# A change to a kernel

A Trainium2 kernel in Tile. Each change is traced through the code before it is run; then its result is given, and at the end why.

## The inputs

From the reference program:

~~~python
D_MODEL = 1024
BATCH = 1
SEQ = 256
DEPTH = 2
D_FF = 2816
MLA_HEADS = 8
Q_LORA = 256
KV_LORA = 128
QK_NOPE = 64
QK_ROPE = 32
V_HEAD = 64
QK_HEAD = QK_NOPE + QK_ROPE
MLA_WIDTH = MLA_HEADS * V_HEAD
ROPE_THETA = 10000.0
Q_BLOCK = 128
POOL_WINDOWS = (2, 4, 8, 16)
POOL_GROUPS = len(POOL_WINDOWS)
POOL_WIDTH = D_MODEL - MLA_WIDTH
POOL_GROUP_DIM = POOL_WIDTH // POOL_GROUPS
EVEN_IN = Q_LORA + KV_LORA + QK_ROPE + POOL_WIDTH
CHUNK = 128
SG_GROUPS = 4
SG_WIDTH = D_MODEL
SG_GROUP_DIM = SG_WIDTH // SG_GROUPS
EPS = 1e-6
N_EVEN = (DEPTH + 1) // 2
N_ODD = DEPTH // 2
MAX_POS_OFFSET = 4096
kernel_name = "hybrid_mla_pool_gmlp_macaron"
_drawn_inputs = setup_inputs
def setup_inputs(seed: int = 0) -> dict:
    key = jax.random.key(seed)
    ks = jax.random.split(key, 24)
    f32 = jnp.float32
    def nrm(k, shape, fan_in):
        return jax.random.normal(k, shape, f32) * (fan_in ** -0.5)
    def gain(k, shape):
        return 1.0 + 0.02 * jax.random.normal(k, shape, f32)
    x = jax.random.normal(ks[0], (BATCH, SEQ, D_MODEL), f32)
    offset = jax.random.randint(ks[1], (BATCH, 1), 0, MAX_POS_OFFSET, dtype=jnp.int32)
    positions = (offset + jnp.arange(SEQ, dtype=jnp.int32)[None, :]).astype(jnp.int32)
    return {
        "x": x,
        "positions": positions,
        "ffn_norm": gain(ks[2], (DEPTH, 2, D_MODEL)),
        "ffn_w_gate": nrm(ks[3], (DEPTH, 2, D_MODEL, D_FF), D_MODEL),
        "ffn_w_up": nrm(ks[4], (DEPTH, 2, D_MODEL, D_FF), D_MODEL),
        "ffn_w_down": nrm(ks[5], (DEPTH, 2, D_FF, D_MODEL), D_FF),
        "mix_norm": gain(ks[6], (DEPTH, D_MODEL)),
        "even_w_in": nrm(ks[7], (N_EVEN, D_MODEL, EVEN_IN), D_MODEL),
        "q_a_norm": gain(ks[8], (N_EVEN, Q_LORA)),
        "kv_a_norm": gain(ks[9], (N_EVEN, KV_LORA)),
        "w_uq": nrm(ks[10], (N_EVEN, Q_LORA, MLA_HEADS * QK_HEAD), Q_LORA),
        "w_ukv": nrm(ks[11], (N_EVEN, KV_LORA, MLA_HEADS * (QK_NOPE + V_HEAD)), KV_LORA),
        "q_norm": gain(ks[12], (N_EVEN, QK_HEAD)),
        "k_norm": gain(ks[13], (N_EVEN, QK_HEAD)),
        "pool_w": nrm(ks[14], (N_EVEN, POOL_GROUPS, POOL_GROUP_DIM, POOL_GROUP_DIM), POOL_GROUP_DIM),
        "pool_scale": gain(ks[15], (N_EVEN, POOL_WIDTH)),
        "even_w_out": nrm(ks[16], (N_EVEN, D_MODEL, D_MODEL), D_MODEL),
        "odd_w_in": nrm(ks[17], (N_ODD, D_MODEL, 2 * SG_WIDTH), D_MODEL),
        "sg_norm": gain(ks[18], (N_ODD, SG_WIDTH)),
        "sg_w": nrm(ks[19], (N_ODD, SG_GROUPS, CHUNK, CHUNK), CHUNK),
        "sg_b": gain(ks[20], (N_ODD, SG_GROUPS, CHUNK)),
        "odd_w_out": nrm(ks[21], (N_ODD, SG_WIDTH, D_MODEL), SG_WIDTH),
    }
def setup_inputs(seed=0):
    import zlib
    import numpy as np
    out = dict(_drawn_inputs(seed))
    spreads = {}
    factors = {'ffn_norm': 3.743,
     'mix_norm': 3.137,
     'q_a_norm': 8.0,
     'kv_a_norm': 8.0,
     'q_norm': 8.0,
     'k_norm': 8.0,
     'pool_scale': 13.556,
     'sg_norm': 44.095,
     'sg_b': 31.201}
    for name, (base, spread) in spreads.items():
        noise = np.random.default_rng([zlib.crc32(name.encode()), seed]).standard_normal(out[name].shape)
        drawn = base * np.exp(spread * noise) if base else spread * noise
        out[name] = __import__('jax').numpy.asarray(drawn.astype(out[name].dtype))
    for name, factor in factors.items():
        out[name] = (out[name] * factor).astype(out[name].dtype)
    return out
~~~

## The kernel

This version passes the check below. Parts that the changes do not touch are left out, as marked.

~~~python
from contextlib import ExitStack
import numpy as np
import concourse.bass as bass
import concourse.tile as tile
from concourse import mybir
from concourse._compat import with_exitstack
F32 = mybir.dt.float32
F32R = mybir.dt.float32r
I32 = mybir.dt.int32
AF = mybir.ActivationFunctionType
ALU = mybir.AluOpType
AX = mybir.AxisListType
P = 128
T = 256
TB = T // P
D = 1024
KD = D // P
FF = 2816
FB = 256
NB = FF // FB
H = 8
NOPE = 64
ROPE = 32
RH = ROPE // 2
QK = NOPE + ROPE
VH = 64
LAT = 416
QL = 256
KVL = 128
NG = 4
WINDOWS = (2, 4, 8, 16)
PAD = 16
CHUNK = 1024
EPS = 1e-6
NEG = -1e30
MAGIC = 12582912.0
WARM = 20
POOL_SPLITS = (9, 13, 15, 17, 18)
SPLIT = 4096.0
INV_2PI = 0.15915494309189535
PI_SAFE = 3.1415925
PAR = {}
_n = 0
for _name, _w in (("ffn", 4 * KD), ("mix", 2 * KD), ("qa", 2), ("kva", 1), ("pscale", NG),
                  ("sgn", KD), ("gq", 1), ("gk", 1)):
    PAR[_name] = _n
    _n += _w
NPAR = _n
CST = {}
_n = 0
for _name, _w in (("ident", P), ("mask", 2 * P), ("tril", P), ("invf", RH), ("invw", NG),
                  ("invc", NG * PAD)):
    CST[_name] = _n
    _n += _w
NCST = _n
def two_pi_parts():
    parts, rest = [], 2.0 * np.pi
    for _ in range(3):
        m, e = np.frexp(rest)
        part = np.ldexp(np.round(m * 2.0**12) / 2.0**12, e)
        parts.append(float(part))
        rest -= part
    parts.append(float(np.float32(rest)))
    return parts
@with_exitstack
def trunk_kernel(
    ctx: ExitStack,
    tc: tile.TileContext,
    par_x0: bass.AP,
    xT: bass.AP,
    pos: bass.AP,
    row: bass.AP,
    cst: bass.AP,
    w_gu: bass.AP,
    w_down: bass.AP,
    ew_lat: bass.AP,
    ew_p: bass.AP,
    w_uq: bass.AP,
    w_ukv: bass.AP,
    pool_w: bass.AP,
    ew_out: bass.AP,
    ow_v: bass.AP,
    ow_u: bass.AP,
    sg_w: bass.AP,
    ow_out: bass.AP,
    outT: bass.AP,
):
    nc = tc.nc
    PSUM = bass.MemoryType.PSUM
    const = ctx.enter_context(tc.tile_pool(name="const", bufs=1))
    wpool = ctx.enter_context(tc.tile_pool(name="weights", bufs=1))
    xpool = ctx.enter_context(tc.tile_pool(name="acts", bufs=1))
    spool = ctx.enter_context(tc.tile_pool(name="small", bufs=2))
    psum = ctx.enter_context(tc.tile_pool(name="psum", bufs=4, space=PSUM))
    ctx.enter_context(tc.manual_schedule())
    uid = [0]
    def nm(s):
        uid[0] += 1
        return f"{s}_{uid[0]}"
    def acc_bank():
        return psum.tile([P, 512], F32, tag="acc", name=nm("acc"))
    def rot_bank():
        return psum.tile([P, 512], F32, tag="rot", name=nm("rot"))
    def small(shape, tag, bufs=2):
        return spool.tile(shape, F32, tag=tag, name=nm(tag), bufs=bufs)
    def ffn_chunks(li):
        gu = [[w_gu[li, b, c] for c in range(4)] for b in range(NB)]
        dn = [w_down[li, b, :, :, h * 512 : (h + 1) * 512].rearrange("j p n -> p j n")
              for h in range(2) for b in range(NB)]
        return sum(gu, []) + dn
    even_in = [ew_lat[c] for c in range(4)] + [ew_p[0, 0], ew_p[0, 1], w_ukv, w_uq[0], w_uq[1],
                                               ew_p[1, 0], ew_p[1, 1]]
    even_out = [ew_out[k] for k in (7, 6, 5, 4, 0, 1, 2, 3)]
    odd_in = [ow_v[k] for k in range(KD)] + [ow_u[c, kh] for c in range(4) for kh in range(2)]
    odd_out = [ow_out[2 * j : 2 * j + 2, :, h * 512 : (h + 1) * 512].rearrange("k p n -> p k n")
               for h in range(2) for j in range(KD // 2)]
    chunks = (ffn_chunks(0) + even_in + even_out + ffn_chunks(1)
              + ffn_chunks(2) + odd_in + odd_out + ffn_chunks(3))
    shared = {len(ffn_chunks(0)) + i for i in POOL_SPLITS}
    RAW = 5
    PAIRS = 6
    LOOK = 3
    HEAD = 4
    st = {"dma": 0, "hi": 0, "split": 0, "use": 0}
    raws, pairs, open_ = {}, {}, {}
    def emit_dma():
        i = st["dma"]
        st["dma"] += 1
        n = int(np.prod(chunks[i].shape[1:]))
        r = wpool.tile([P, CHUNK], F32, tag="raw", name=f"raw_{i}", bufs=RAW)
        raws[i] = (r, n)
        if i >= HEAD:
            dst = r[:, :n]
            if len(chunks[i].shape) == 3:
                dst = dst.rearrange("p (k n) -> p k n", k=chunks[i].shape[1])
            nc.sync.dma_start(dst, chunks[i])
    def emit_hi():
        i = st["hi"]
        st["hi"] += 1
        r, n = raws.pop(i)
        hi = wpool.tile([P, CHUNK], F32R, tag="whi", name=f"whi_{i}", bufs=PAIRS)
        lo = wpool.tile([P, CHUNK], F32R, tag="wlo", name=f"wlo_{i}", bufs=PAIRS)
        pairs[i] = (hi, lo)
        open_[i] = (r, hi, lo, n)
        if i >= HEAD:
            nc.scalar.copy(hi[:, :n], r[:, :n])
    def emit_split():
        i = st["split"]
        st["split"] += 1
        r, hi, lo, n = open_.pop(i)
        if i >= HEAD:
            eng = nc.gpsimd if i in shared else nc.vector
            eng.tensor_sub(lo[:, :n], r[:, :n], hi[:, :n].bitcast(F32))
        return r, hi, lo
    def split(r, hi, lo, cs, eng):
        nc.scalar.copy(hi[:, cs], r[:, cs])
        eng.tensor_sub(lo[:, cs], r[:, cs], hi[:, cs].bitcast(F32))
    def advance(to_split, cap=None):
        def loads():
            while st["dma"] < min(st["split"] + RAW, len(chunks)):
                emit_dma()
        while st["split"] < min(to_split, len(chunks)):
            loads()
            while st["hi"] < min(max(st["split"] + 2, HEAD), cap or len(chunks), len(chunks)):
                emit_hi()
            emit_split()
        loads()
    def next_chunk(k, look=LOOK, cap=None):
        i = st["use"]
        st["use"] += 1
        advance(i + 1 + look, cap)
        hi, lo = pairs.pop(i)
        n = int(np.prod(chunks[i].shape[1:]))
        return tuple(t[:, :n].rearrange("p (k n) -> p k n", k=k) for t in (hi, lo))
    def next_chunks(n, k):
        cap = st["use"] + PAIRS
        return [next_chunk(k, min(LOOK, PAIRS - 1 - i), cap) for i in range(n)]
    def mm3(out, wh, wl, xh, xl, start, stop):
        nc.tensor.matmul(out, wl, xh, start=start, stop=False, skip_group_check=True)
        nc.tensor.matmul(out, wh, xl, start=False, stop=False, skip_group_check=True)
        nc.tensor.matmul(out, wh, xh, start=False, stop=stop, skip_group_check=True)
    def mm2(bank, wh, wl, x, start, stop):
        nc.tensor.matmul(bank[:, 0:T], wl, x[:, 1, :], start=start, stop=False, skip_group_check=True)
        nc.tensor.matmul(bank, wh, x.rearrange("p s t -> p (s t)"), start=False, stop=stop,
                         skip_group_check=True)
    par_h = const.tile([P, NPAR + KD * T], F32, name="par_h")
    par_sb = par_h[:, 0:NPAR]
    hT = par_h[:, NPAR:].rearrange("p (k t) -> p k t", k=KD)
    cst_sb = const.tile([P, NCST], F32, name="cst_sb")
    def pcol(name, i, n=1):
        o = PAR[name] + i
        return par_sb[:, o : o + n]
    def cview(name, n):
        return cst_sb[:, CST[name] : CST[name] + n]
    ident = cview("ident", P)
    ones = const.tile([P, P], F32, name="ones")
    nc.gpsimd.memset(ones, 1.0)
    ones_r = const.tile([P, P], F32R, name="ones_r")
    nc.gpsimd.tensor_copy(ones_r, ones)
    cmean = const.tile([P, 3], F32, name="cmean")
    for i, n in enumerate((D, QL, KVL)):
        nc.gpsimd.memset(cmean[:, i : i + 1], 1.0 / n)
    mhalf = const.tile([P, 16], F32, name="mhalf")
    nc.gpsimd.memset(mhalf, -0.5)
    warm = const.tile([P, 2], F32, name="warm")
    nc.gpsimd.tensor_tensor(warm[:, 1:2], ones[:, 0:1], mhalf[:, 0:1], op=ALU.pow)
    def preload(func):
        nc.scalar.activation(warm[:, 0:1], ones[:, 0:1], func)
    def rsqrt(out, x, n):
        nc.gpsimd.tensor_tensor(out, x, mhalf[:, :n], op=ALU.pow)
    class Norm:
        pass
    def norm_begin(gname, goff):
        s = Norm()
        s.gname, s.goff = gname, goff
        s.x = xpool.tile([P, KD, 2, T], F32R, tag="x", name=nm("x"), bufs=2)
        s.xl, s.xh = s.x[:, :, 0, :], s.x[:, :, 1, :]
        s.sum = None
        return s
    def norm_hi(s, k):
        nc.scalar.activation(s.xh[:, k, :], hT[:, k, :], AF.Copy, scale=pcol(s.gname, s.goff + k))
    def norm_lo(s, k):
        nc.vector.scalar_tensor_tensor(s.xl[:, k, :], hT[:, k, :], pcol(s.gname, s.goff + k),
                                       s.xh[:, k, :].bitcast(F32), op0=ALU.mult, op1=ALU.subtract)
    def norm_sq(s, k, eng=nc.gpsimd):
        sq = small([P, T], "sq", bufs=3)
        nc.scalar.activation(sq, hT[:, k, :], AF.Square)
        if s.sum is None:
            s.sum = sq
        else:
            t = small([P, T], "sqsum", bufs=3)
            eng.tensor_add(t, s.sum, sq)
            s.sum = t
    def norm_sum(s, bank):
# ... lines 235 to 242 left out
        rh = spool.tile([P, TB], F32R, tag="r_hi", name=nm("r_hi"), bufs=2)
# ... lines 244 to 246 left out
        s.dg = spool.tile([P, 2, T], F32R, tag="diag", name=nm("diag"), bufs=1)
# ... lines 248 to 251 left out
    def norm_row(s, half=False, bank=None):
        bc = (s.bank if bank is None else bank)[:, T : 2 * T]
        for tb in range(TB):
            ts = slice(tb * P, (tb + 1) * P)
# ... lines 256 to 265 left out
    def bank3(b):
        return b.rearrange("p (m t) -> p m t", m=2)
    def residual(accs, m):
        nc.vector.tensor_add(hT[:, m, :], bank3(accs[m // 2])[:, m % 2, :], hT[:, m, :])
    def add_halves(out, tmp, banks):
        for i, bank in enumerate(banks):
            nc.scalar.copy(tmp[:, i, :], bank[:, 0:T])
        for i, bank in enumerate(banks):
            nc.vector.tensor_add(out[:, i, :], bank[:, T:], tmp[:, i, :])
    def add_bank(bank, m):
        for half in (bank[:, T:], bank[:, 0:T]):
            nc.vector.tensor_add(hT[:, m, :], half, hT[:, m, :])
    def finisher(add, nxt):
        def step(m):
            if m < KD:
                add(m)
                norm_hi(nxt, m)
            if m > 0:
                norm_lo(nxt, m - 1)
                norm_sq(nxt, m - 1)
        return step
    def finish(add, nxt):
        step = finisher(add, nxt)
        for m in range(KD + 1):
            step(m)
    def out_tile(accs, m, w, a, first, last):
        ms = slice(m * P, (m + 1) * P)
        mm3(bank3(accs[m // 2])[:, m % 2, :], w[0][:, 0, ms], w[1][:, 0, ms], a[0], a[1],
            start=first and m % 2 == 0, stop=last)
    def ffn(s, nxt_args, sets, first=False):
        with tc.tile_pool(name=nm("ffn"), bufs=2) as fp:
            def gate_up(b, hooks={}):
                banks = [sets[b % 2]() for _ in range(4)]
                kk = 2
                for c in range(KD // kk):
                    if c in hooks:
                        hooks[c]()
                    wh, wl = next_chunk(kk)
                    for kc in range(kk):
                        k = c * kk + kc
                        for i, bank in enumerate(banks):
                            ms = slice(i * P, (i + 1) * P)
                            mm2(bank, wh[:, kc, ms], wl[:, kc, ms], s.x[:, k], k == 0, k == KD - 1)
                return banks
            def evacuate(banks):
                gu = fp.tile([P, 4, T], F32, tag="gu", name=nm("gu"))
                a = fp.tile([P, 4, T], F32, tag="a", name=nm("a"), bufs=1)
                add_halves(gu, a, banks)
                return gu
            pp = fp.tile([P, 2 * NB, 2, T], F32R, tag="pp", name=nm("pp"), bufs=1)
            def epilogue(b, gu):
                bc = lambda r: r.unsqueeze(1).to_broadcast([P, 2, T])
                t, p = gu[:, 0:2, :], gu[:, 2:4, :]
                nc.vector.tensor_mul(t, t, bc(s.rb))
                nc.scalar.activation(t, t, AF.Silu)
                nc.vector.tensor_mul(p, p, bc(s.rbh))
                nc.vector.tensor_mul(p, p, t)
                out = pp[:, 2 * b : 2 * b + 2]
                nc.scalar.copy(out[:, :, 1, :], p)
                nc.vector.tensor_sub(out[:, :, 0, :], p, out[:, :, 1, :].bitcast(F32))
            held = {}
            def late(b):
                epilogue(b, held.pop(b))
            def mid():
                norm_row(s, half=True, bank=sets[1]() if first else None)
                late(0)
            def squares(ks):
                for k in ks:
                    norm_sq(s, k, nc.vector)
            if first:
# ... lines 336 to 338 left out
                for b in range(3, NB):
                    hooks[b] = {1: lambda b=b: late(b - 2)}
            else:
                hooks = {1: {0: lambda: norm_sum(s, sets[0]()), 2: mid}}
            for b in range(NB):
                held[b] = evacuate(gate_up(b, hooks.get(b, {})))
                if b > 0 and not first:
                    late(b)
                if first and b == 3:
                    early_loads()
            nxt = norm_begin(*nxt_args) if nxt_args else None
            K = 2 * NB
            banks = {}
            def down(k, m, w, last=K - 1):
                ms = slice((m % 4) * P, (m % 4 + 1) * P)
                mm2(banks[m], w[0][:, k % 2, ms], w[1][:, k % 2, ms], pp[:, k], k == 0, k == last)
            def end_tile(m, w):
                for k in range(K - 6, K - 3):
                    down(k, m, w[(k - K + 6) // 2], K - 4)
                add_bank(banks[m], m)
                end = sets[1]()[:, 0:T]
                ms = slice((m % 4) * P, (m % 4 + 1) * P)
                for k in range(K - 3, K):
                    wh, wl = w[(k - K + 6) // 2]
                    mm3(end, wh[:, k % 2, ms], wl[:, k % 2, ms], pp[:, k, 1, :], pp[:, k, 0, :],
                        k == K - 3, k == K - 1)
                nc.vector.tensor_add(hT[:, m, :], end, hT[:, m, :])
                nc.sync.dma_start(outT[m], hT[:, m, :])
            def add(m):
                add_bank(banks[m], m)
                if nxt is None:
                    nc.sync.dma_start(outT[m], hT[:, m, :])
            step = finisher(add, nxt) if nxt is not None else (lambda m: add(m) if m < KD else None)
            for hf in range(2):
                ms = range(4 * hf, 4 * hf + 4)
                for m in ms:
                    banks[m] = sets[1 - hf]()
                for b in range(NB - 3 * hf):
                    w = next_chunk(2)
                    for j in range(2):
                        for m in ms:
                            down(2 * b + j, m, w)
                    if hf == 1 and b < 4:
                        step(b)
                    if first and hf == 0 and b in (1, 3):
                        late(NB - 2 + b // 2)
                    if first and hf == 0 and b == 5:
                        rope_tables()
            ws = next_chunks(3, 2)
            for m in range(4, KD):
                if nxt is None and m == KD - 1:
                    end_tile(m, ws)
                    break
# ... lines 392 to 396 left out
    row_sb = const.tile([P, 2 * ROPE + NG * P], F32, name="row_sb")
    rope_q = const.tile([P, 2, TB, ROPE], F32, name="rope_q")
    rope_k = const.tile([P, 2, TB, ROPE], F32, name="rope_k")
    def rope_tables():
        pi = small([P, TB], "posi", bufs=1)
        nc.vector.tensor_copy(pi, pi_i)
        W = TB * RH
        ang = const.tile([P, 2, TB, RH], F32, name="ang")
# ... lines 405 to 408 left out
        n = const.tile([P, 2, TB, RH], F32, name="turns")
        nh = const.tile([P, 2, TB, RH], F32, name="turns_h")
        tmp = const.tile([P, 2, TB, RH], F32, name="turns_t")
# ... lines 412 to 420 left out
        for c in two_pi_parts():
            for part in (nh, n):
                y = const.tile([P, 2, TB, RH], F32, tag="ang_y", name=nm("ang_y"), bufs=2)
# ... lines 424 to 438 left out
    pool_w_sb = const.tile([P, NG, P], F32, name="pool_w_sb")
    sg_w_sb = const.tile([P, NG, P], F32, name="sg_w_sb")
    pi_i = const.tile([P, TB], I32, name="pos_i")
    def early_loads():
        for dst, src in ((row_sb, row), (pi_i, pos), (pool_w_sb, pool_w),
                         (sg_w_sb, sg_w)):
            nc.sync.dma_start(dst, src)
        nc.gpsimd.tensor_mul(sg_w_sb, sg_w_sb, cview("tril", P).unsqueeze(1).to_broadcast([P, NG, P]))
    def even_mixer(s, nxt_args):
        with tc.tile_pool(name="even", bufs=1) as ep:
            def et(shape, tag, dt=F32, bufs=1):
                return ep.tile(shape, dt, tag=tag, name=nm(tag), bufs=bufs)
# ... lines 451 to 453 left out
            for t in (padb, sA, sB):
                nc.gpsimd.memset(t[:, :, 0:PAD], 0.0)
            lat_ps = [rot_bank(), rot_bank()]
            for c in range(4):
                wh, wl = next_chunk(2)
                for kc in range(2):
                    k = 2 * c + kc
                    for tb in range(TB):
                        ts = slice(tb * P, (tb + 1) * P)
                        mm3(lat_ps[tb][:, 0:LAT], s.xh[:, k, ts], s.xl[:, k, ts], wh[:, kc, :],
                            wl[:, kc, :], start=k == 0, stop=k == KD - 1)
            norm_sum(s, acc_bank())
            r1 = s.r
            lat = et([P, TB, LAT], "lat")
# ... lines 468 to 496 left out
            def pool_in(c, mid=None, look=LOOK):
                bank = rot_bank()
                p_ps[c] = bank
                for kh in range(2):
                    if kh == 1 and mid is not None:
                        mid()
                    wh, wl = next_chunk(4, look)
                    for k4 in range(4):
                        k = kh * 4 + k4
                        for m in range(2):
                            ms = slice(m * P, (m + 1) * P)
                            mm3(bank3(bank)[:, m, :], wh[:, k4, ms], wl[:, k4, ms], s.xh[:, k, :],
                                s.xl[:, k, :], start=k == 0 and m == 0, stop=k == KD - 1)
            ckvh, ckvl = et([P, T], "ckvh", F32R), et([P, T], "ckvl", F32R)
            cqh, cql = et([P, 2, T], "cqh", F32R), et([P, 2, T], "cql", F32R)
            def turn_lat():
                ckvT, cqT = rot_bank(), rot_bank()
                for tb in range(TB):
                    ts = slice(tb * P, (tb + 1) * P)
# ... lines 516 to 536 left out
            def pool_scaled(c):
                nc.vector.tensor_mul(padb[:, 2 * c : 2 * c + 2, PAD:], bank3(p_ps[c]),
                                     s.rb.unsqueeze(1).to_broadcast([P, 2, T]))
            def window_sums(gs, eng):
                a, b = gs[0], gs[-1] + 1
                src, steps = padb, NG - a
                for i in range(steps):
                    dst, sh = (sA, sB)[i % 2], WINDOWS[i] // 2
                    n = min(b, NG - i)
                    eng.tensor_add(dst[:, a:n, PAD:], src[:, a:n, PAD:],
                                   src[:, a:n, PAD - sh : PAD + T - sh])
                    if NG - 1 - i in gs:
                        wsum[NG - 1 - i] = dst[:, NG - 1 - i, PAD:]
                    src = dst
                    yield
            def window_edges(gs, eng):
                for g in gs:
                    i = NG - 1 - g
                    eng.tensor_mul(edge[:, g, :], wsum[g][:, 0:PAD],
                                   cview("invc", NG * PAD)[:, i * PAD : (i + 1) * PAD])
            def window_means(gs):
                for g in gs:
                    i = NG - 1 - g
                    nc.vector.scalar_tensor_tensor(wsum[g], wsum[g], 1.0 / WINDOWS[i], padb[:, g, PAD:],
                                                   op0=ALU.mult, op1=ALU.subtract)
            def window_starts(gs, eng):
                for g in gs:
                    eng.tensor_sub(wsum[g][:, 0:PAD], edge[:, g, :], padb[:, g, PAD : 2 * PAD])
            q_ps, kv_ps = {}, {}
            ukvh, ukvl = next_chunk(1, 2)
            for tb in range(TB):
                ts = slice(tb * P, (tb + 1) * P)
                for hf in range(2):
                    bank = acc_bank()
                    kv_ps[tb, hf] = bank
                    cs = slice(hf * 512, (hf + 1) * 512)
# ... lines 573 to 580 left out
            def k_stats(tb):
                sqk = et([P, H, QK], "sq", bufs=2)[:, :, 0:NOPE]
                for hf in range(2):
                    src = kv_ps[tb, hf].rearrange("p (h e) -> p h e", h=4)
                    nc.scalar.activation(sqk[:, 4 * hf : 4 * hf + 4, :], src[:, :, 0:NOPE], AF.Square)
                nc.vector.tensor_reduce(ssk[tb], sqk, axis=AX.X, op=ALU.add)
                nc.vector.tensor_scalar(ssk[tb], ssk[tb], rqk2[:, 1, tb : tb + 1], sspe[:, tb : tb + 1],
                                        op0=ALU.mult, op1=ALU.add)
            def k_pow(tb):
                rsqrt(rkh[tb], ssk[tb], H)
            def k_scale(tb):
                ka, kb = small([P, H], "ka"), small([P, H], "kb")
                nc.vector.tensor_scalar(kb, rkh[tb], r1[:, tb : tb + 1], None, op0=ALU.mult)
                nc.vector.tensor_scalar(ka, rkh[tb], rqk[:, 1, tb : tb + 1], None, op0=ALU.mult)
                kn = et([P, H, QK], "knat", bufs=2)
                nats["k", tb] = kn
                nats["kb", tb] = kb
                for hf in range(2):
                    src = kv_ps[tb, hf].rearrange("p (h e) -> p h e", h=4)
                    nc.vector.tensor_mul(kn[:, 4 * hf : 4 * hf + 4, 0:NOPE], src[:, :, 0:NOPE],
                                         ka[:, 4 * hf : 4 * hf + 4].unsqueeze(2).to_broadcast([P, 4, NOPE]))
            def k_pe(tb):
                nc.gpsimd.tensor_mul(nats["k", tb][:, :, NOPE:],
                                     kro[:, tb, :].unsqueeze(1).to_broadcast([P, H, ROPE]),
                                     nats["kb", tb].unsqueeze(2).to_broadcast([P, H, ROPE]))
            def v_out(tb):
                for hf in range(2):
                    src = kv_ps[tb, hf].rearrange("p (h e) -> p h e", h=4)
                    nc.scalar.activation(v_sb[:, tb, 4 * hf : 4 * hf + 4, :], src[:, :, NOPE:],
                                         AF.Copy, scale=rqk[:, 1, tb : tb + 1])
            def q_out(tb):
                qn = et([P, H, QK], "qnat", bufs=2)
                nats["q", tb] = qn
                for hf in range(2):
                    src = q_ps[tb, hf][:, 0 : 4 * QK].rearrange("p (h e) -> p h e", h=4)
                    nc.scalar.copy(qn[:, 4 * hf : 4 * hf + 4, :], src)
            def q_rope(tb):
                qr = nats["q", tb][:, :, NOPE:QK]
                cb = lambda i, a, b: rope_q[:, i, tb, a:b].unsqueeze(1).to_broadcast([P, H, b - a])
                t1 = et([P, H, ROPE], "qro_1")
                t2 = et([P, H, ROPE], "qro_2")
                nc.gpsimd.tensor_mul(t2[:, :, 0:RH], qr[:, :, RH:ROPE], cb(1, 0, RH))
                nc.gpsimd.tensor_mul(t2[:, :, RH:ROPE], qr[:, :, 0:RH], cb(1, RH, ROPE))
                nc.gpsimd.tensor_mul(t1, qr, cb(0, 0, ROPE))
                nc.gpsimd.tensor_add(qr, t1, t2)
            def q_squares(tb):
                sqq = et([P, H, QK], "sq", bufs=2)
                nats["sq", tb] = sqq
                nc.scalar.activation(sqq, nats["q", tb], AF.Square)
            def q_sum(tb):
                nc.vector.tensor_reduce(ssq[tb], nats["sq", tb], axis=AX.X, op=ALU.add)
                nc.vector.tensor_scalar(ssq[tb], ssq[tb], rqk2[:, 0, tb : tb + 1], EPS, op0=ALU.mult,
                                        op1=ALU.add)
            def q_scale(tb):
                rsqrt(rqh[:, tb, :], ssq[tb], H)
                nc.gpsimd.tensor_scalar(rqh[:, tb, :], rqh[:, tb, :], rqk[:, 0, tb : tb + 1],
                                        float(QK) ** -0.5, op0=ALU.mult, op1=ALU.mult)
# ... lines 638 to 650 left out
            window_means((0, 1))
            uq = [next_chunk(1, 1), next_chunk(1, 1)]
            for tb in range(TB):
                ts = slice(tb * P, (tb + 1) * P)
                for hf in range(2):
                    bank = rot_bank()
                    q_ps[tb, hf] = bank
                    cs = slice(hf * 4 * QK, (hf + 1) * 4 * QK)
# ... lines 659 to 677 left out
            comb = xpool.tile([P, KD, 2, T], F32R, tag="x", name="comb", bufs=2)
            cl, ch = comb[:, :, 0, :], comb[:, :, 1, :]
            def pool_mix(c, bank):
                todo = [(2 * c + m, KD - 1 - 2 * c - m, bank3(bank)[:, m, :]) for m in range(2)]
                for g, k, dst in todo:
                    nc.tensor.matmul(dst, pool_w_sb[:, NG - 1 - g, :], wsum[g], start=True, stop=True)
                for g, k, src in todo:
                    nc.scalar.activation(ch[:, k, :], src, AF.Copy, scale=pcol("pscale", NG - 1 - g))
                for g, k, src in todo:
                    nc.vector.scalar_tensor_tensor(cl[:, k, :], src, pcol("pscale", NG - 1 - g),
                                                   ch[:, k, :].bitcast(F32), op0=ALU.mult,
                                                   op1=ALU.subtract)
            mix_ps = acc_bank()
            accs = [acc_bank() for _ in range(4)]
            nxt = norm_begin(*nxt_args)
            todo = []
            look_of = {7: 1, 6: 1, 5: 2, 4: 3, 0: 3, 1: 3, 2: 4, 3: 3}
            def queue(k):
                w = []
                for m in range(KD):
                    todo.append((k, m, w))
            def fill(n):
                for _ in range(min(n, len(todo))):
                    k, m, w = todo.pop(0)
                    if not w:
                        w.append(next_chunk(1, look_of[k]))
                    out_tile(accs, m, w[0], (ch[:, k, :], cl[:, k, :]), k == 7, k == 3)
            for k in (7, 6, 5, 4):
                queue(k)
            def turn_qk(tb):
                for name, dst, gain in (("q", qT, "gq"), ("k", kT, "gk")):
                    for hf in range(2):
                        bank = rot_bank()
                        for h4 in range(4):
                            nc.tensor.transpose(bank[0:QK, h4 * P : (h4 + 1) * P],
                                                nats[name, tb][:, 4 * hf + h4, :], ident)
                        d = dst[0:QK, 4 * hf : 4 * hf + 4, tb * P : (tb + 1) * P]
                        b4 = bank[0:QK].rearrange("p (h t) -> p h t", h=4)
                        g = pcol(gain, 0)[0:QK]
                        if hf == 0:
                            nc.scalar.activation(d, b4, AF.Copy, scale=g)
                        else:
                            nc.vector.tensor_scalar(d, b4, g, None, op0=ALU.mult)
            pool_mix(0, mix_ps)
            turn_qk(0)
            q_sum(1)
            q_scale(1)
            fill(2)
            turn_qk(1)
            advance(st["use"] + 1)
            fill(6)
            mask = cview("mask", 2 * P)
            soft, tr, on = {}, {}, {}
            def scores(h):
                if h >= H:
                    return
                bank = rot_bank()
                nc.tensor.matmul(bank[:, 0:P], qT[0:QK, h, 0:P], kT[0:QK, h, 0:P], start=True, stop=True)
                nc.tensor.matmul(bank[:, P : 3 * P], qT[0:QK, h, P:T], kT[0:QK, h, :], start=True,
                                 stop=True)
                sm = et([P, 3 * P], "sm", bufs=2)
                mx = small([P, TB], "mx")
                nc.vector.tensor_tensor_reduce(sm[:, 0:P], bank[:, 0:P], mask[:, P : 2 * P], 1.0,
                                               4 * NEG, ALU.add, ALU.max, mx[:, 0:1])
                nc.vector.tensor_tensor_reduce(sm[:, P : 3 * P], bank[:, P : 3 * P], mask, 1.0,
                                               4 * NEG, ALU.add, ALU.max, mx[:, 1:2])
                nb = small([P, TB], "nb")
                nc.vector.scalar_tensor_tensor(nb, mx, -1.0, rqh[:, :, h], op0=ALU.mult, op1=ALU.mult)
                soft[h] = (sm, nb)
            def exps(h):
                if h >= H:
                    return
                sm, nb = soft[h]
                sums = small([P, TB], "sums", bufs=3)
                for qb, cs in ((0, slice(0, P)), (1, slice(P, 3 * P))):
                    nc.scalar.activation(sm[:, cs], sm[:, cs], AF.Exp, bias=nb[:, qb : qb + 1],
                                         scale=rqh[:, qb, h : h + 1], accum_out=sums[:, qb : qb + 1])
                soft[h] = (sm, sums)
            def turn(h):
                if h >= H:
                    return
                sm, sums = soft.pop(h)
                rs = small([P, TB], "rs", bufs=3)
                nc.vector.reciprocal(rs, sums)
                bank = rot_bank()
                for i in range(3):
                    nc.tensor.transpose(bank[:, i * P : (i + 1) * P], sm[:, i * P : (i + 1) * P], ident)
                pT = et([P, 3 * P], "pT", bufs=2)
                nc.scalar.copy(pT, bank[:, 0 : 3 * P])
                tr[h] = (bank, pT, rs)
            def values(h):
                bank, pT, rs = tr.pop(h)
                o = bank[:, 3 * P :].rearrange("p (b e) -> p b e", b=TB)
                nc.tensor.matmul(o[:, 0, :], pT[:, 0:P], v_sb[:, 0, h, :], start=True, stop=True)
                nc.tensor.matmul(o[:, 1, :], pT[:, P : 2 * P], v_sb[:, 0, h, :], start=True, stop=False)
                nc.tensor.matmul(o[:, 1, :], pT[:, 2 * P : 3 * P], v_sb[:, 1, h, :], start=False,
                                 stop=True)
                j = h // 2
                if h % 2 == 0:
                    on[j] = et([P, TB, P], "on", bufs=2)
                e = (h % 2) * VH
                nc.vector.tensor_mul(on[j][:, :, e : e + VH], o, rs.unsqueeze(2).to_broadcast([P, TB, VH]))
                if h % 2 == 1:
                    on[j] = (bank, on[j])
            def pair_out(j):
                bank, o = on.pop(j)
                for qb in range(TB):
                    nc.tensor.transpose(bank[:, qb * P : (qb + 1) * P], o[:, qb, :], ident)
                nc.scalar.copy(ch[:, j, :], bank[:, 0:T])
                nc.vector.tensor_sub(cl[:, j, :], bank[:, 0:T], ch[:, j, :].bitcast(F32))
                queue(j)
            scores(0)
            exps(0)
            for _ in steps23:
                pass
            window_edges((2, 3), nc.vector)
            fill(3)
            scores(1)
            exps(1)
            window_means((2, 3))
            window_starts((2, 3), nc.vector)
            fill(3)
            turn(0)
            fill(1)
            for h in range(H):
                scores(h + 2)
                if h % 2 == 0 and h > 0:
                    pair_out(h // 2 - 1)
                if h == 0:
                    pool_mix(1, rot_bank())
                values(h)
                turn(h + 1)
                exps(h + 2)
                fill(4 if h < 6 else 3)
            fill(5)
            pair_out(H // 2 - 1)
            preload(AF.Silu)
            fill(2 * KD * 4)
            finish(lambda m: residual(accs, m), nxt)
        return nxt
    def odd_mixer(s, nxt_args):
        with tc.tile_pool(name="odd", bufs=1) as op:
            def ot(shape, tag, dt=F32, bufs=1):
                return op.tile(shape, dt, tag=tag, name=nm(tag), bufs=bufs)
            v_ps = [[rot_bank() for _ in range(2)] for _ in range(TB)]
            for k in range(KD):
                wh, wl = next_chunk(1)
                for tb in range(TB):
                    ts = slice(tb * P, (tb + 1) * P)
                    for hf in range(2):
                        cs = slice(hf * 512, (hf + 1) * 512)
                        mm3(v_ps[tb][hf], s.xh[:, k, ts], s.xl[:, k, ts], wh[:, 0, cs], wl[:, 0, cs],
                            start=k == 0, stop=k == KD - 1)
            norm_sum(s, acc_bank())
            v_sb = ot([P, TB, D], "v_sb")
            ss = small([P, TB, 2], "vss")
            for tb in range(TB):
                for hf in range(2):
                    vs = v_sb[:, tb, hf * 512 : (hf + 1) * 512]
                    nc.scalar.activation(vs, v_ps[tb][hf], AF.Gelu_apprx_tanh, scale=s.r[:, tb : tb + 1])
                    junk = ot([P, 512], "vsq", bufs=2)
                    nc.vector.tensor_tensor_reduce(junk, vs, vs, 1.0, 0.0, ALU.mult, ALU.add,
                                                   ss[:, tb, hf : hf + 1])
            rv = small([P, TB], "rv")
            nc.vector.tensor_add(rv, ss[:, :, 0], ss[:, :, 1])
            nc.vector.tensor_scalar(rv, rv, 1.0 / D, EPS, op0=ALU.mult, op1=ALU.add)
            rvr = small([P, TB], "rvr")
            rsqrt(rvr, rv, TB)
            wt = ot([P, TB, NG, P], "wt")
            for n in range(TB):
                nc.vector.tensor_scalar(wt[:, n], sg_w_sb, rvr[:, n : n + 1], None, op0=ALU.mult)
            u_sb = ot([P, KD, T], "u_sb")
            zz = xpool.tile([P, KD, 2, T], F32R, tag="x", name="zz", bufs=2)
            zl, zh = zz[:, :, 0, :], zz[:, :, 1, :]
            mixed, zs = {}, {}
            def u_block(c, mid=lambda: None, end=lambda: None):
                banks = [acc_bank() for _ in range(2)]
                for kh in range(2):
                    if kh == 1:
                        mid()
                    wh, wl = next_chunk(4)
                    for k4 in range(4):
                        k = kh * 4 + k4
                        for m in range(2):
                            ms = slice(m * P, (m + 1) * P)
                            mm2(banks[m], wh[:, k4, ms], wl[:, k4, ms], s.x[:, k], k == 0, k == KD - 1)
                end()
                t = ot([P, 2, T], "ut", bufs=2)
                add_halves(t, ot([P, 2, T], "ua"), banks)
                nc.vector.tensor_mul(t, t, s.rb.unsqueeze(1).to_broadcast([P, 2, T]))
                nc.scalar.activation(u_sb[:, 2 * c : 2 * c + 2, :], t, AF.Gelu_apprx_tanh)
            def mix_block(c):
                bank = rot_bank() if c < NG - 1 else acc_bank()
                mixed[c] = bank
                for m in range(2):
                    ct = 2 * c + m
                    for n in range(TB):
                        nc.tensor.matmul(bank3(bank)[:, m, n * P : (n + 1) * P],
                                         v_sb[:, n, ct * P : (ct + 1) * P], wt[:, n, c, :],
                                         start=True, stop=True)
            def gate(c):
                bank = mixed.pop(c)
                bias = row_sb[:, 2 * ROPE + c * P : 2 * ROPE + (c + 1) * P]
                z = ot([P, 2, T], "z", bufs=2)
                for m in range(2):
                    nc.vector.scalar_tensor_tensor(
                        z[:, m, :].rearrange("p (n t) -> p n t", n=TB),
                        bank3(bank)[:, m, :].rearrange("p (n t) -> p n t", n=TB), pcol("sgn", 2 * c + m),
                        bias.unsqueeze(1).to_broadcast([P, TB, P]), op0=ALU.mult, op1=ALU.add)
                nc.vector.tensor_mul(z, z, u_sb[:, 2 * c : 2 * c + 2, :])
                nc.scalar.copy(zh[:, 2 * c : 2 * c + 2, :], z)
                zs[c] = z
            def gate_lo(c):
                cs = slice(2 * c, 2 * c + 2)
                nc.vector.tensor_sub(zl[:, cs, :], zs.pop(c), zh[:, cs, :].bitcast(F32))
            u_block(0, end=lambda: norm_row(s, bank=rot_bank()))
            for c in range(1, NG):
                def mid():
                    mix_block(c - 1)
                    gate(c - 1)
                u_block(c, mid)
                gate_lo(c - 1)
            nxt = norm_begin(*nxt_args)
            banks = {}
            def out(k, m, w):
                ms = slice((m % 4) * P, (m % 4 + 1) * P)
                mm2(banks[m], w[0][:, k % 2, ms], w[1][:, k % 2, ms], zz[:, k], k == 0, k == KD - 1)
            step = finisher(lambda m: add_bank(banks[m], m), nxt)
            for m in range(4):
                banks[m] = rot_bank()
            for j in range(KD // 2):
                w = next_chunk(2)
                if j == 1:
                    gate_lo(NG - 1)
                for k in (2 * j, 2 * j + 1):
                    for m in range(4):
                        out(k, m, w)
                if j == 0:
                    mix_block(NG - 1)
                    gate(NG - 1)
            for m in range(4, KD):
                banks[m] = acc_bank()
            w = next_chunk(2)
            for k in range(2):
                for m in range(4, KD):
                    out(k, m, w)
            ws = next_chunks(3, 2)
            for m in range(4):
                step(m)
            for m in range(4, KD):
                for k in range(2, KD):
                    out(k, m, ws[k // 2 - 1])
                step(m)
            step(KD)
        return nxt
    const.tile([P, 88], F32, name="align")
    spool.tile([P, 8], F32, tag="align", name="align_small", bufs=1)
    wu = const.tile([P, T], mybir.dt.bfloat16, name="wu")
    nc.vector.memset(wu, 0.0)
    warm_ps = acc_bank()
    nc.scalar.dma_start(par_h[:, 0 : NPAR + T], par_x0)
    nc.scalar.dma_start(hT[:, 1, :], xT[0])
    preload(AF.Silu)
    for _ in range(WARM):
        nc.tensor.matmul(warm_ps[:, 0:T], wu[:, 0:P], wu, start=True, stop=True)
    s = norm_begin("ffn", 0)
    head = []
    for c in range(HEAD):
        emit_dma()
        for k in (2 * c, 2 * c + 1):
            if k > 0 and k % 2 == 0:
                nc.sync.dma_start(hT[:, k : k + 2, :], xT[k - 1 : k + 1].rearrange("k p t -> p k t"))
            w = FB if k == 0 else 2 * FB
            for o in range((k % 2) * 2 * FB, (k % 2 + 1) * 2 * FB, w):
                nc.sync.dma_start(raws[c][0][:, o : o + w], chunks[c][:, o : o + w])
                head.append((k, c, slice(o, o + w)))
    for _ in range(HEAD):
        emit_hi()
    parts = [emit_split() for _ in range(HEAD)]
    seen = set()
    for k, c, cs in head:
        if k not in seen:
            if k == 0:
                nc.vector.tensor_scalar(s.xh[:, k, :], hT[:, k, :], pcol(s.gname, s.goff), None,
                                        op0=ALU.mult)
            else:
                norm_hi(s, k)
            norm_lo(s, k)
        split(*parts[c], cs, nc.vector)
        seen.add(k)
    s = ffn(s, ("mix", 0), (acc_bank, rot_bank), first=True)
    s = even_mixer(s, ("ffn", KD))
    s = ffn(s, ("ffn", 2 * KD), (rot_bank, acc_bank))
    s = ffn(s, ("mix", KD), (acc_bank, rot_bank))
    s = odd_mixer(s, ("ffn", 3 * KD))
    ffn(s, None, (rot_bank, acc_bank))
def _lay_out(inp):
    f = np.float32
    a = {k: np.asarray(v) for k, v in inp.items()}
    c = np.ascontiguousarray
    out = {}
    xT = c(a["x"].reshape(T, D).T).reshape(KD, P, T)
    def cols(v):
        return v.reshape(-1, P).T
    one = np.ones((ROPE,), f)
    def head_gain(g):
        return np.concatenate([g[:NOPE], one, np.ones((P - QK,), f)]).reshape(P, 1)
    par = np.concatenate([
        cols(a["ffn_norm"]), cols(a["mix_norm"]), cols(a["q_a_norm"]), cols(a["kv_a_norm"]),
        cols(a["pool_scale"]), cols(a["sg_norm"]), head_gain(a["q_norm"][0]),
        head_gain(a["k_norm"][0])], axis=1)
    out["par_x0"] = c(np.concatenate([par, xT[0]], axis=1))
    out["xT"] = c(xT[1:])
    out["pos"] = c(a["positions"].reshape(TB, P).T)
    rowv = np.concatenate([a["q_norm"][0, NOPE:], a["k_norm"][0, NOPE:], a["sg_b"].reshape(-1)])
    out["row"] = c(np.broadcast_to(rowv, (P, rowv.size)))
    i = np.arange(P)
    tri = np.where(i[None, :] <= i[:, None], 0.0, NEG).astype(f)
    mask = np.concatenate([np.zeros((P, P), f), tri], axis=1)
    tril = (i[:, None] <= i[None, :]).astype(f)
    invf = (np.float32(10000.0) ** (-np.arange(0, ROPE, 2, dtype=f) / np.float32(ROPE))).astype(f)
    invw = np.array([1.0 / w for w in WINDOWS], f)
    invc = np.concatenate([1.0 / np.minimum(np.arange(PAD) + 1, w) for w in WINDOWS]).astype(f)
    rows = np.concatenate([invf, invw, invc])
    out["cst"] = c(np.concatenate([np.eye(P, dtype=f), mask, tril,
                                   np.broadcast_to(rows, (P, rows.size))], axis=1))
    def tiles(w, kk, n):
        K, N = w.shape
        return w.reshape(K // (P * kk), kk, P, N // n, n).transpose(3, 0, 2, 1, 4).reshape(
            N // n, K // (P * kk), P, kk * n)
    gate, up = a["ffn_w_gate"].reshape(4, D, FF), a["ffn_w_up"].reshape(4, D, FF)
    gu = np.stack([gate.reshape(4, D, NB, FB), up.reshape(4, D, NB, FB)], axis=3)
    gu = gu.reshape(4, 4, 2, P, NB, 2 * FB).transpose(0, 4, 1, 3, 2, 5)
    out["w_gu"] = c(gu).reshape(4, NB, 4, P, 4 * FB)
    out["w_down"] = c(a["ffn_w_down"].reshape(4, NB, 2, P, D))
    e = a["even_w_in"][0]
    p0 = QL + KVL + ROPE
    ep = np.concatenate([e[:, p0 + g * P : p0 + (g + 1) * P] for g in (3, 2, 1, 0)], axis=1)
    out["ew_lat"] = c(tiles(e[:, 0:p0], 2, LAT)[0])
    out["ew_p"] = c(tiles(ep, 4, 256))
    out["w_uq"] = c(a["w_uq"].reshape(2, P, H * QK))
    out["w_ukv"] = c(a["w_ukv"].reshape(P, H * (NOPE + VH)))
    out["pool_w"] = c(a["pool_w"][0].transpose(1, 0, 2))
    out["ew_out"] = c(a["even_w_out"].reshape(KD, P, D))
    o = a["odd_w_in"][0]
    out["ow_v"] = c(o[:, D:].reshape(KD, P, D))
    out["ow_u"] = c(tiles(o[:, :D], 4, 256))
    out["sg_w"] = c(a["sg_w"][0].transpose(2, 0, 1))
    out["ow_out"] = c(a["odd_w_out"].reshape(KD, P, D))
    return out
def kernel(**inputs):
    import concourse.bacc as _bacc
    from concourse.bass_utils import run_bass_kernel_spmd as _run
    arrays = _lay_out(inputs)
    nc = _bacc.Bacc("TRN2", target_bir_lowering=False, num_devices=1)
    args = [nc.dram_tensor(k, v.shape, mybir.dt.from_np(v.dtype), kind="ExternalInput").ap()
            for k, v in arrays.items()]
    args.append(nc.dram_tensor("outT", (KD, P, T), F32, kind="ExternalOutput").ap())
    with tile.TileContext(nc) as tc:
        trunk_kernel(tc, *args)
    r = _run(nc, [arrays], core_ids=[0])
# ... lines 1039 to 1041 left out
~~~

## The check

Each version is built for the chip and then run in the instruction-level simulator with its race detector on. The run must end, and the outputs must be finite and agree with the reference within bounds. A version can fail by a data race, a semaphore race, a deadlock, NaN or inf, wrong values, a read of memory that it has not written, or a refusal by the build. The simulator fills memory that was never written with NaN and refuses most reads of bytes that still belong to an earlier tile. Tile gives a tile its slot at its first write; tiles of one tag take their slots in the order in which the code first writes them, while other ready work may be reordered; a deadlock over slots is found when the kernel is built.

## Change 1, to the kernel above

~~~diff
--- before.py
+++ after.py
@@ -36,6 +36,7 @@
 MAGIC = 12582912.0
 WARM = 20
 POOL_SPLITS = (9, 13, 15, 17, 18)
+OUT_ORDER = ((0, 0), (0, 1), (0, 2), (1, 0), (0, 3), (1, 1), (1, 2), (1, 3))
 SPLIT = 4096.0
 INV_2PI = 0.15915494309189535
 PI_SAFE = 3.1415925
@@ -113,7 +114,7 @@
     even_out = [ew_out[k] for k in (7, 6, 5, 4, 0, 1, 2, 3)]
     odd_in = [ow_v[k] for k in range(KD)] + [ow_u[c, kh] for c in range(4) for kh in range(2)]
     odd_out = [ow_out[2 * j : 2 * j + 2, :, h * 512 : (h + 1) * 512].rearrange("k p n -> p k n")
-               for h in range(2) for j in range(KD // 2)]
+               for h, j in OUT_ORDER]
     chunks = (ffn_chunks(0) + even_in + even_out + ffn_chunks(1)
               + ffn_chunks(2) + odd_in + odd_out + ffn_chunks(3))
     shared = {len(ffn_chunks(0)) + i for i in POOL_SPLITS}
@@ -796,7 +797,7 @@
             exps(1)
             window_means((2, 3))
             window_starts((2, 3), nc.vector)
-            fill(3)
+            fill(5)
             turn(0)
             fill(1)
             for h in range(H):
@@ -903,24 +904,20 @@
                 ms = slice((m % 4) * P, (m % 4 + 1) * P)
                 mm2(banks[m], w[0][:, k % 2, ms], w[1][:, k % 2, ms], zz[:, k], k == 0, k == KD - 1)
             step = finisher(lambda m: add_bank(banks[m], m), nxt)
-            for m in range(4):
-                banks[m] = rot_bank()
-            for j in range(KD // 2):
+            for hf, j in OUT_ORDER[:5]:
+                ms = range(4 * hf, 4 * hf + 4)
+                if j == 0:
+                    for m in ms:
+                        banks[m] = acc_bank() if hf else rot_bank()
                 w = next_chunk(2)
                 if j == 1:
                     gate_lo(NG - 1)
                 for k in (2 * j, 2 * j + 1):
-                    for m in range(4):
+                    for m in ms:
                         out(k, m, w)
-                if j == 0:
+                if hf == 0 and j == 0:
                     mix_block(NG - 1)
                     gate(NG - 1)
-            for m in range(4, KD):
-                banks[m] = acc_bank()
-            w = next_chunk(2)
-            for k in range(2):
-                for m in range(4, KD):
-                    out(k, m, w)
             ws = next_chunks(3, 2)
             for m in range(4):
                 step(m)
~~~

### Trace

**Step 1. The diff by hunk.**
- `OUT_ORDER` is a new constant: eight (h, j) pairs.
- `odd_out` takes its chunk order from `OUT_ORDER`. This touches the weight streams `raw`, `whi` and `wlo`.
- `even_mixer`: one `fill(3)` before `turn(0)` becomes `fill(5)`. This touches the PE order of `out_tile`, the `accs` banks, `comb` (tag `x`) and the calls of `next_chunk`.
- `odd_mixer`: the first five output chunks go through one loop over `OUT_ORDER[:5]`. This touches `banks[0..7]`, the `rot` and `acc` tags, and the places of `gate_lo`, `mix_block` and `gate`.
- The old separate block for chunk (1, 0) is removed.

**Step 2. Does the chunk order still match its use?**
The load order is (0,0), (0,1), (0,2), (1,0), (0,3), (1,1), (1,2), (1,3). The loop over `OUT_ORDER[:5]` takes the first five with `next_chunk(2)`. `next_chunks(3, 2)` then takes (1,1), (1,2), (1,3). They are read as `ws[k // 2 - 1]`: k=2,3 give ws[0], k=4,5 give ws[1], k=6,7 give ws[2]. All eight pairs occur once, and each chunk still holds 2 x 512 columns. The call sequence is still five single calls and one triple, so the look-ahead arithmetic is unchanged.

**Step 3. The odd loop by hand.**
- (0,0): `banks[0..3]` are four `rot` banks; k=0,1 with `start` at k=0; then `mix_block(3)` and `gate(3)`.
- (0,1): `gate_lo(3)` pops `zs[3]`; k=2,3.
- (0,2): k=4,5.
- (1,0): `banks[4..7]` are four `acc` banks; k=0,1. The guard `hf == 0 and j == 0` keeps `mix_block` from running twice.
- (0,3): k=6,7, with `stop` at k=7.

`gate_lo` is met once, since (1,1) is outside the slice. `zz[:, 6:8]` is first read by a matmul at (0,3). Its high half comes from `gate(3)` and its low half from `gate_lo(3)`, both emitted earlier.

**Step 4. Can the acc slots lock up at (1,0)?**
The `acc` sequence is two banks for `u_block(2)`, two for `u_block(3)`, one for `mix_block(3)`, then four for m=4..7. The fourth of these needs the slot of `mixed[3]`. Its reader is the `scalar_tensor_tensor` in `gate(3)`, emitted at the end of (0,0). The `u_block(3)` banks are read by `add_halves`, earlier still. None of these readers waits on a matmul of (1,0). The half-open groups in `rot` and `acc` lie in eight different banks, so the `first_mm` of one clears no bits of another; the Trainium skill's PSUM page limits that clearing to one 2 KiB bank. This part closes.

**Step 5. The even mixer: how far does the queue run?**
`for k in (7, 6, 5, 4): queue(k)` appends eight items for each k, 32 in all. Items 0-7 are k=7, items 8-15 are k=6, items 16-23 are k=5.

`fill` is defined after the omitted stretches of this function, so every call of it is printed. In the old version:
- `fill(2)`, `fill(6)`: items 0-7.
- `fill(3)` after `window_edges`: items 8-10.
- `fill(3)` before `turn(0)`: items 11-13.
- `fill(1)` after `turn(0)`: item 14.

That is 15 items, which ends inside k=6.

In the new version:
- `fill(2)`, `fill(6)`: items 0-7.
- `fill(3)`: items 8-10.
- `fill(5)`: items 11-15, which ends k=6.
- `fill(1)`: item 16, which is k=5, m=0.

**Step 6. Who has written `ch[:, 5, :]` and `cl[:, 5, :]` by item 16?**
Item 16 calls `out_tile(accs, 0, w[0], (ch[:, 5, :], cl[:, 5, :]), False, False)`. Its `mm3` reads all 256 columns of both halves of `comb[:, 5]`.

The writers of `comb` are `pool_mix` and `pair_out`. In `pool_mix(c, bank)` the k index is `KD - 1 - 2 * c - m`.
- `pool_mix(0, mix_ps)`: k=7 and k=6, emitted before the first `fill`.
- `pool_mix(1, rot_bank())`: k=5 and k=4.
- `pair_out(j)`: `ch[:, j, :]` and `cl[:, j, :]` for j=0..3.

`pool_mix(1, ...)` stands inside `for h in range(H)` under `if h == 0`. That loop begins after the `fill(1)` that pops item 16. `pair_out` never touches index 5. In the code's order, the k=5 operand is read before any write of it.

**Step 7. Could something order the later write in front of the read?**
The queue is a Python list popped at trace time, and `todo` holds no data dependence. The k=5 entries are queued before `pool_mix(1)` is traced, with no gate such as `pair_out` gives with its own `queue(j)`. A dependency traced in this order makes the later ACT and Vector writes of index 5 wait for the earlier matmul read (a write after a read). It cannot feed them to that read. PE also takes its matmuls in program order, and the `pool_w_sb` matmuls of `pool_mix(1)` come after item 16.

**Step 8. What bytes does the read meet?**
`comb` is a tile of tag `x` with `bufs=2`. The first `x` tile is the first ffn's, the second is the mix norm's, and `comb` takes the slot of the first. Its slot is given at its first write, the `ch[:, 7, :]` copy in `pool_mix(0)`. Index 5 under `comb` is untouched then, so those bytes still hold the first ffn's normalised input. The simulator refuses most reads of bytes that belong to an earlier tile. No earlier PE instruction of this version has such a fault.

**Step 9. Does the shifted `next_chunk` lock up before that?**
Item 16 calls `next_chunk(1, look_of[5])` with a look of 2. For use index i it splits through i+2 and emits the high half through at most i+3. That needs the pair slot of i-3. The k=6 chunk is i-1, and all eight of its matmuls are already emitted. The `accs` banks are open since k=7, so no new slot is requested. No cycle appears.

**Step 10. Weighing.**
The odd-mixer reorder is consistent in chunks, banks and gate places. The one fault is the k=5 item popped before `pool_mix(1)` in the even mixer. It holds on every schedule, because the read precedes the write in the traced order. The extra two items in `fill(5)` are legal by themselves; the following `fill(1)` crosses the border. Stale data might otherwise show as wrong values, but the refused read comes first. The forecast is a refused read of memory not written under `comb`.

Verdict before the run: it reads memory that it has not written, or goes out of bounds (chance of passing: 3 in 100).

### Result

The version read memory that it had not written, or went out of bounds.

~~~text
RuntimeError: Attempt to read data for sbuf tensor comb_2449 (id: 386) accessed memory that's potentially conflicting with
  - x_2_120 (line 217, id: 20)
~~~

## Trying a fix

Steps 6 and 8 found this: comb_2449 (id 386) is `comb`, read at k=5 by item 16; x_2_120 (line 217, id 20) is the first ffn's `x`, whose slot `comb` took. Dropping the following `fill(1)` keeps the asked `fill(5)` and ends at item 15.

~~~diff
--- before.py
+++ after.py
@@ -800,5 +800,4 @@
             fill(5)
             turn(0)
-            fill(1)
             for h in range(H):
                 scores(h + 2)
~~~

Sixteen items now precede the head loop, so item 16 pops after `pool_mix(1, rot_bank())`. Item 32 (k=0) pops at h=4, after `pair_out(0)`; items 40 and 48 likewise follow their writers. Every new weight chunk is still requested in the same `fill` call as in the passing kernel. The remaining risk is the odd mixer's new order, which the first fault hid; its banks, gates and chunks match by count. Chance of passing: 92 in 100.

The patched version passed the check.

The run confirms that sixteen items ahead of the head loop pass the check, with the odd-mixer reorder kept; the patched version was not run on a chip. The patch cures the fault. It keeps `fill(5)` and gives up the one queue item between `turn(0)` and the loop. Tracing `pool_mix(1, rot_bank())` after `window_starts((2, 3), nc.vector)` and before `fill(1)` is another place to mend, untested.

## Why change 1 failed

The deciding rule is that an operand's write must be traced before its read; it comes from the code and the simulator's refusal. Before the change these lines were protected by the count alone: 15 items were popped ahead of the head loop, and the next `fill` came after `pool_mix(1, rot_bank())`. A chip would be harmed (not run): the code gives the matmul no earlier write to wait for, so it would add a product of stale data into `accs[0]`.

The trace in hindsight. Steps 5 and 6 decided it, and their counts hold. The tile in the message bears out step 8's claim that `comb` takes the slot of the first `x` tile.

Step 8 has one false phrase: "the first ffn's normalised input". `norm_hi` and `norm_lo` scale `hT` by the gain only; the row factor `s.rb` is applied later, in `epilogue`. Step 9 miscounts in "all eight of its matmuls": the k=6 chunk has eight `out_tile` calls, and each `mm3` issues three matmuls, so there are 24. All of them are emitted before item 16, so its conclusion stands.

The doubt about `odd_mixer` (steps 2 to 4) is settled for the check by the patched version, which passed with that reorder kept. Step 9's claim about the slots is settled too. A deadlock over slots is found when the kernel is built, and the failing version got through the build with item 16 at the earlier place: the refused read comes from the simulator. No deciding step rested on left-out lines.

To carry over. When a change pops more items from a trace-time work queue, count the pops up to each producer call and find who writes the operand of the last item popped; here the queue carried no dependency of its own.
